# A change to a kernel

A Trainium2 kernel in raw Bass. Each change is traced through the code before it is run; then its result is given, and at the end why.

## The inputs

From the reference program:

~~~python
D_MODEL = 2048
BATCH = 1
SEQ = 256
DEPTH = 1
DEC_BATCH = 8
DEC_SEQ = 1
PAST_LEN = 2048
PAGE_SIZE = 128
D_MIX = D_MODEL
D_HGRN = D_MIX // 2
HGRN_DK = 128
HGRN_DV = 128
HGRN_HEADS = D_HGRN // HGRN_DV
D_FORGET = HGRN_HEADS * HGRN_DK
D_POOL = D_MIX - D_HGRN
POOL_WINDOWS = (2, 4, 8, 16)
N_POOL = len(POOL_WINDOWS)
D_PG = D_POOL // N_POOL
POOL_BUF = max(POOL_WINDOWS) - 1
D_IN = 2 * D_FORGET + 2 * D_HGRN + D_POOL
D_FF = -(-(8 * D_MODEL) // (3 * 256)) * 256
PLE_DIM = 256
CHUNK = 16
EPS = 1e-6
kernel_name = "hymba_hgrn2_multiscale_pool_decoder"
_drawn_inputs = setup_inputs
def setup_inputs(seed: int = 0) -> dict:
    key = jax.random.key(seed)
    ks = jax.random.split(key, 20)
    f32 = jnp.float32
    def nrm(k, shape, scale):
        return jax.random.normal(k, shape, f32) * scale
    def gain(k, shape):
        return 1.0 + 0.02 * jax.random.normal(k, shape, f32)
    return {
        'x_prompt': nrm(ks[0], (BATCH, SEQ, D_MODEL), 1.0),
        'x_sample': nrm(ks[1], (DEC_BATCH, DEC_SEQ, D_MODEL), 1.0),
        'state_hgrn': nrm(ks[2], (DEPTH, DEC_BATCH, HGRN_HEADS, HGRN_DK, HGRN_DV), 0.5),
        'state_pool': nrm(ks[3], (DEPTH, DEC_BATCH, POOL_BUF, D_POOL), 1.0),
        'p_prompt': nrm(ks[4], (DEPTH, BATCH, SEQ, PLE_DIM), 1.0),
        'p_sample': nrm(ks[5], (DEPTH, DEC_BATCH, DEC_SEQ, PLE_DIM), 1.0),
        'g_mix': gain(ks[6], (DEPTH, D_MODEL)),
        'w_in': nrm(ks[7], (DEPTH, D_MODEL, D_IN), D_MODEL ** -0.5),
        'lb_logits': nrm(ks[8], (DEPTH, D_FORGET), 0.5),
        'g_head': gain(ks[9], (DEPTH, HGRN_DV)),
        'w_pool': nrm(ks[10], (DEPTH, N_POOL, D_PG, D_PG), D_PG ** -0.5),
        'pool_scale': gain(ks[11], (DEPTH, D_POOL)),
        'w_out': nrm(ks[12], (DEPTH, D_MIX, D_MODEL), D_MIX ** -0.5),
        'g_ffn': gain(ks[13], (DEPTH, D_MODEL)),
        'w_gate_up': nrm(ks[14], (DEPTH, D_MODEL, 2 * D_FF), D_MODEL ** -0.5),
        'w_down': nrm(ks[15], (DEPTH, D_FF, D_MODEL), D_FF ** -0.5),
        'w_ple': nrm(ks[16], (DEPTH, PLE_DIM, D_MODEL), PLE_DIM ** -0.5),
        'g_ple': gain(ks[17], (DEPTH, D_MODEL)),
        'w_ple_gate': nrm(ks[18], (DEPTH, D_MODEL, D_MODEL), D_MODEL ** -0.5),
        'g_final': gain(ks[19], (D_MODEL,)),
    }
def setup_inputs(seed=0):
    import zlib
    import numpy as np
    out = dict(_drawn_inputs(seed))
    spreads = {}
    factors = {'g_head': 7.106, 'pool_scale': 5.444, 'g_ffn': 4.746, 'g_ple': 7.438, 'g_final': 2.91}
    for name, (base, spread) in spreads.items():
        noise = np.random.default_rng([zlib.crc32(name.encode()), seed]).standard_normal(out[name].shape)
        drawn = base * np.exp(spread * noise) if base else spread * noise
        out[name] = __import__('jax').numpy.asarray(drawn.astype(out[name].dtype))
    for name, factor in factors.items():
        out[name] = (out[name] * factor).astype(out[name].dtype)
    return out
~~~

## The kernel

This version passes the check below. Parts that the changes do not touch are left out, as marked.

~~~python
from contextlib import ExitStack
import numpy as np
import concourse.bass as bass
from concourse import mybir
ALU = mybir.AluOpType
ACT = mybir.ActivationFunctionType
F32 = mybir.dt.float32
F16 = mybir.dt.float16
U8 = mybir.dt.uint8
P = 128
D = 2048
KT = D // P
# ... lines 13 to 28 left out
TPG = COLS // P
RAW_SLOTS = 4
HL_SLOTS = 8
AHEAD = 4
WSCALE = 1024.0
NSCALE = 8.0
HSCALE = 0.25
# ... lines 36 to 38 left out
C_H = 1.0 / (WSCALE * HSCALE)
# ... lines 40 to 49 left out
class Stage:
    def __init__(self, prev, groups, bpg, closed=False, vstep=None, after_pad=0, dmas=1,
                 narrow=False, by_block=False, tpg=TPG):
        self.dmas, self.narrow = dmas, narrow
        self.groups, self.bpg, self.closed, self.after_pad = groups, bpg, closed, after_pad
# ... lines 55 to 61 left out
        self.b_end = self.b0 + groups * bpg
        self.v_end = self.v0 + groups * self.vstep
        closings = groups * (bpg if closed else 1)
# ... lines 65 to 67 left out
        self.l_end = [self.l0[s] + groups * self.per[s] * dmas for s in range(RAW_SLOTS)]
# ... lines 69 to 86 left out
    def one_tile(self, i):
        return self.narrow and isinstance(i, int) and i == self.groups - 1
# ... lines 89 to 106 left out
S_DOWN = Stage(S_FFN, D // 256, FT // 4, vstep=FT // 4 + 1, by_block=True, tpg=2)
S_GATE = Stage(S_DOWN, 4, 8, after_pad=1, narrow=True)
NBLOCKS = S_GATE.b_end
# ... lines 110 to 199 left out
def build(nc, io):
    with ExitStack() as ctx:
        def sb(name, shape, dt=F32):
            return ctx.enter_context(nc.sbuf_tensor(name, shape, dt))
        def sem(name):
            return ctx.enter_context(nc.semaphore(name))
# ... lines 206 to 220 left out
        h_all = hid[:, :].rearrange("p (k t) -> p k t", t=TOK)
# ... lines 222 to 246 left out
        y_blk = big[:, 5 * D // 2:5 * D // 2 + 12 * SEQ].rearrange("p (c m k f) -> p c m k f", c=3, m=8, f=32)
        y_rows = nc.dram_tensor("y_rows", (3, 32, 8, COLS), F32, kind="Internal").ap()
        h_smp, y_smp = (big[:, 2 * D + n * P:2 * D + (n + 1) * P] for n in range(2))
        pd_hi = big[:, 0:HEADS * TOK // 2].bitcast(F16).rearrange("p (k t) -> p k t", t=TOK)
        pd_lo = big[:, HEADS * TOK // 2:HEADS * TOK].bitcast(F16).rearrange("p (k t) -> p k t", t=TOK)
        scores = mix[:, 0:1024].rearrange("p (a h t) -> p a h t", a=2, h=4)
        k_end16 = mix[:, 1536:2560].bitcast(F16).rearrange("p (n h a d) -> p n h a d", n=2, h=4, a=2)
        v16 = mix[:, 2560:3584].bitcast(F16).rearrange("p (n h a v) -> p n h a v", n=2, h=4, a=2)
        sc16 = xe[:, 4160:5696].bitcast(F16).rearrange("p (n a h t) -> p n a h t", n=2, a=3, h=4)
        kv_smp = xe[:, 0:512].bitcast(F16).rearrange("p (s h j d) -> p s h j d", s=2, h=2, j=2)
        buf_tok = xe[0:NSAMP * POOL_BUF, 1024:2048]
        WPAD = 16
        win = [xe[:, 2048 + 544 * n:2592 + 544 * n].rearrange("p (h t) -> p h t", h=2) for n in range(2)]
        u_last = xe[0:POOL_BUF + NSAMP, 3136:4160]
        kv_wide = [xe[:, n:n + 1024].bitcast(F16).rearrange("p (s c r) -> p s c r", s=2, r=32) for n in (3136, 1024)]
        sb_sum = sb("sb_sum", [P, 8, NSAMP])
        state = sb("state", [P, 2, NSAMP, P])
        s16 = sb("s16", [P, 2, NSAMP, P], F16)
        t16 = mix[:, :].bitcast(F16).rearrange("p (h f q t) -> p h f q t", h=2, f=4, t=HALF_T)
        s_hi = (s16[:, 0], xe[:, 512:1024].bitcast(F16).rearrange("p (b v) -> p b v", b=NSAMP))
        s_lo = (s16[:, 1], mix[:, 3584:4096].bitcast(F16).rearrange("p (b v) -> p b v", b=NSAMP))
        q16 = sb("q16", [P, HEADS, NSAMP, 2], F16)
        s_final = sb("s_final", [P, 4, P])
        o_tok = sb("o_tok", [P, HEADS, 2, P])
        s_sum = [x.bitcast(F16).rearrange("p (f h q c) -> p f h q c", f=4, h=2, c=P)
                 for x in (state[:].rearrange("p h b v -> p (h b v)"), o_tok[:].rearrange("p h a v -> p (h a v)"))]
        gate_t = sb("gate_t", [P, TPG, TOK])
        a32 = sb("a32", [P, 2, TOK])
        tg32 = sb("tg32", [P, 2, TOK])
        dt16 = [x.bitcast(F16) for x in (mix[:, :], big[:, 2 * FFW:2 * FFW + 4 * TOK], spare[:, 660:660 + 4 * TOK])]
        dt16 += [s16[:].rearrange("p a b v -> p (a b v)")[:, 0:4 * TOK]]
        dt16 += [x.rearrange("p a t -> p (a t)").bitcast(F16) for x in (a32[:], tg32[:], gate_t[:, 0:2])]
        dt16 = [x.rearrange("p (h f q t) -> p h f q t", h=2, f=4, t=HALF_T) for x in dt16]
        ident = sb("ident", [P, P])
        ones = sb("ones", [P, P])
        ident16 = sb("ident16", [P, P], F16)
        masks = sb("masks", [P, MASKS], U8)
        rcnt = sb("rcnt", [P, 4, 16])
        win_sel = sb("win_sel", [NSAMP * POOL_BUF, 4, NSAMP])
        vec = sb("vec", [P, NVEC])
        gm8 = sb("gm8", [P, KT])
        gf8 = sb("gf8", [P, KT])
        gh8 = sb("gh8", [P, 1])
        ps8 = sb("ps8", [P, 8])
        lbt = sb("lbt", [P, 4, 8])
        nomlb = sb("nomlb", [P, 8])
        ss = sb("ss", [P, 3])
        rs = sb("rs", [P, 3])
        rt = sb("rt", [P, HEADS * 2])
        ss_o = sb("ss_o", [P, HEADS, 2])
        rs_o = sb("rs_o", [P, HEADS, 2])
        o_smp = sb("o_smp", [P, HEADS, NSAMP])
        o_sq = sb("o_sq", [P, HEADS, NSAMP])
# ... lines 300 to 306 stand in the diff
        ss10, rs10, nt10 = (gate_t[:, n, 0:2 + NSAMP] for n in range(3))
        sq_act, sq_dve = gate_t[:, 3, 0:2], gate_t[:, 3, 8:10]
        xs_sq = mix[:, 0:KT * NSAMP].rearrange("p (k b) -> p k b", b=NSAMP)
        xs_n = mix[:, KT * NSAMP:2 * KT * NSAMP].rearrange("p (k b) -> p k b", b=NSAMP)
        xs_ssq = mix[:, 2 * KT * NSAMP:2 * KT * NSAMP + NSAMP]
        idle16 = hi[:, HL_SLOTS - 1, 0:TOK]
        acc = ctx.enter_context(nc.psum_tensor("acc", [P, TPG, 512], F32))
        wrk = ctx.enter_context(nc.psum_tensor("wrk", [P, JOB_BANKS, 512], F32))
        es_bank = JOB["es"] % JOB_BANKS
        third = [wrk[:, (es_bank + n) % JOB_BANKS, :] for n in (1, 2)]
        class Sums:
            def __init__(self, half, last=False):
                self.pair = acc[:, 2 * half:2 * half + 2, 0:TOK]
                self.a, self.b, self.c = acc[:, 2 * half, :], acc[:, 2 * half + 1, :], third[half]
                self.p1, self.p5, self.p7 = (self.c[:, n * HALF_T:(n + 1) * HALF_T] for n in range(3))
                self.p2, self.p3, self.p6 = (self.a[:, n * HALF_T:(n + 1) * HALF_T] for n in range(3))
                self.p4 = self.b[:, 0:HALF_T]
                if last:
                    self.p6, self.p7 = self.p7, self.p6
        banks = [Sums(0), Sums(1)]
        last_banks = Sums(1, last=True)
        landed = [sem(f"landed{s}") for s in range(RAW_SLOTS)]
        hi_done, lo_done, used = sem("hi_done"), sem("lo_done"), sem("used")
        acc_done, acc_free = sem("acc_done"), sem("acc_free")
        gate_ready = sem("gate_ready")
        job_done = sem("job_done")
        drained = {"act": sem("drained_act"), "dve": sem("drained_dve")}
        x_in = [sem("x_in0"), sem("x_in1"), sem("x_in_smp")]
        id_in, c_in, v_in, p_in, buf_in = sem("id_in"), sem("c_in"), sem("v_in"), sem("p_in"), sem("buf_in")
        state_in = [sem("state_in0"), sem("state_in1")]
        state_out = [sem("state_out0"), sem("state_out1")]
        stored, buf_stored = sem("stored"), sem("buf_stored")
        const_ready, idle_ready, xq_ready, ns_ready = sem("const_ready"), sem("idle_ready"), sem("xq_ready"), sem("ns_ready")
        xs_ready, ns_hi = sem("xs_ready"), sem("ns_hi")
        x_blk_in, masks_ready, x_ready = sem("x_blk_in"), sem("masks_ready"), sem("x_ready")
        sq_ready, mean_ready, rstd_ready, xn_ready = sem("sq_ready"), sem("mean_ready"), sem("rstd_ready"), sem("xn_ready")
        n_hi_ready, n_ready, n_odd = sem("n_hi_ready"), sem("n_ready"), sem("n_odd")
        q16_ready, s_hi_ready, s_lo_ready = sem("q16_ready"), sem("s_hi_ready"), sem("s_lo_ready")
        lev_ready, tot_ready, zero_ready = sem("lev_ready"), sem("tot_ready"), sem("zero_ready")
        tok_hi, sc_ready = sem("tok_hi"), sem("sc_ready")
        sf_out = sem("sf_out")
        pool_ready, pd_hi_ready, pd_ready = sem("pool_ready"), sem("pd_hi_ready"), sem("pd_ready")
        mix_tmp, mix_hi, mix_ready = sem("mix_tmp"), sem("mix_hi"), sem("mix_ready")
        chain = sem("chain")
        esum_ready, hsq_ready, diag_ready = sem("esum_ready"), sem("hsq_ready"), sem("diag_ready")
        out_chain, ffn_chain, down_chain, gate_chain = (sem(n) for n in ("out_chain", "ffn_chain", "down_chain", "gate_chain"))
# ... lines 353 to 358 stand in the diff
        ff_ready, hg_ready, xn_o = sem("ff_ready"), sem("hg_ready"), sem("xn_o")
        t_ready, sum_ready, p1_ready, up_chain, ff_hi_ready = (
            sem(n) for n in ("t_ready", "sum_ready", "p1_ready", "up_chain", "ff_hi_ready"))
        down_sums, down_p1, h_ready, nh_ready = (sem(n) for n in ("down_sums", "down_p1", "h_ready", "nh_ready"))
        half_done = sem("half_done")
        named = {"used": used, "acc_done": acc_done}
        def ntmp(k):
            return (a32, tg32)[k % 4 // 2][:, k % 2, :]
        def y_bank(eng, name):
            eng.wait_ge(job_done, job_value(name))
            return wrk[:, JOB[name] % JOB_BANKS, :]
        def y_cols(c):
            return slice(Y_GROUPS[c][0] * P, (Y_GROUPS[c][-1] + 1) * P)
        def late_bank(n, cols):
            return n if cols is LATE_COLS else n - LATE_TILES[0]
        def wait_tile(eng, st, i, n, j=0):
            name, value = st.tile_done(i, n, j)
            eng.wait_ge(named[name], value)
        def rows(ap):
            return ap.rearrange("o (k p) n -> p (o k) n", p=P)
        w_in, w_out, w_ple, w_down, w_gate = (rows(io[n]) for n in ("w_in", "w_out", "w_ple", "w_down", "w_ple_gate"))
        w_gu = io["w_gate_up"].rearrange("o (k p) (s n) -> p (o k) s n", p=P, s=2)
        w_pool = io["w_pool"].rearrange("o g (k p) n -> p (o g) k n", p=P)
        def y_turns(queue, c):
            queue.wait_ge(y_turned, 2 * (c + 1))
            for q in range(4):
                dst = y_rows[c].rearrange("r m (k q f) -> q r (m k) f", q=4, f=32)[q]
                src = y_blk[32 * q:32 * q + 32, c].rearrange("r m k f -> r (m k) f")
                queue.dma_start(dst, src).then_inc(y_out[c], 16)
            queue.wait_ge(y_out[c], 16 * 4)
            for a in range(2):
                for m in range(4):
                    queue.dma_start(y_tok[32 * m:32 * m + 32, a, y_cols(c)], y_rows[c, :, 4 * a + m, :]).then_inc(y_in[c], 16)
        block = ctx.enter_context(nc.Block())
        @block.sync
        def _(sp):
            def load(st, i, j, src, first=False):
                if not first:
                    sp.wait_ge(lo_done, st.block(i, j) - st.raw_before(i, j) + 1)
                s = st.raw_slot(j)
                dst = raw[:, s, :]
                if st.dmas == 2:
                    dst = dst.rearrange("p (k s n) -> p k s n", k=BLOCK_KT, s=2)
                    for half in range(2):
                        sp.dma_start(dst[:, :, half, :], src[:, :, half, :]).then_inc(landed[s], 16)
                    return
                if len(src.shape) == 3:
                    dst = dst.rearrange("p (k n) -> p k n", k=src.shape[1])
                elif len(src.shape) == 4:
                    dst = dst.rearrange("p (g k n) -> p g k n", g=src.shape[1], k=src.shape[2])
                sp.dma_start(dst, src).then_inc(landed[s], 16)
            def std(w):
                return lambda i, j: w[:, 2 * j:2 * j + 2, bass.ds(i * COLS, COLS)]
# ... lines 412 to 417 left out
            for i in range(S_IN.groups):
# ... lines 419 to 433 left out
            with sp.Fori(0, S_FFN.groups) as i:
                for j in range(8):
                    load(S_FFN, i, j, gate_up(i, j))
            with sp.Fori(0, S_DOWN.groups) as i:
                for j in range(S_DOWN.bpg):
                    load(S_DOWN, i, j, w_down[:, 4 * j:4 * j + 4, bass.ds(i * 256, 256)])
            for j in range(8):
                load(S_GATE, 0, j, std(w_gate)(0, j))
            with sp.Fori(1, S_GATE.groups - 1) as i:
                for j in range(8):
                    load(S_GATE, i, j, std(w_gate)(i, j))
            for j in range(8):
                load(S_GATE, S_GATE.groups - 1, j, one_tile(w_gate)(S_GATE.groups - 1, j))
# ... lines 447 to 463 left out
        def _(pool):
# ... lines 465 to 484 left out
            def x_blocks(ns):
                for n in ns:
# ... lines 487 to 523 left out
        def _(act):
            def split(st, i, j, half=0):
                act.wait_ge(landed[st.raw_slot(j)], 16 * st.landed(i, j))
                b = st.block(i, j)
                if not (isinstance(b, int) and b < HL_SLOTS):
                    act.wait_ge(used, b - st.hl_before(i, j) + 1)
                nc.scalar.activation(hi[:, st.hl_slot(j, half), :], raw[:, st.raw_slot(j), :], ACT.Copy,
                                     scale=WSCALE).then_inc(hi_done, 1)
            def gates(st, i, ns, c, j=0, reuse=False):
                for n in ns:
                    if reuse:
                        act.wait_ge(acc_free, st.tile(i, n) - (TPG - 1))
                    wait_tile(act, st, i, n, j)
                    if st is S_IN and IN_KIND[i] == "f":
                        head, tail, smp = pieces(gate_t[:, n, :])
                        nc.scalar.activation(head, acc[:, n, 0:P], ACT.Sigmoid, scale=c)
                        nc.scalar.activation(backwards(tail), acc[:, n, P:SEQ], ACT.Sigmoid, scale=c)
                        nc.scalar.activation(smp, acc[:, n, SEQ:TOK], ACT.Sigmoid, scale=c).then_inc(gate_ready, 1)
                        continue
                    nc.scalar.activation(gate_t[:, n, :], acc[:, n, 0:TOK], ACT.Sigmoid, scale=c).then_inc(gate_ready, 1)
            def group(st, i, evac, nxt=None, between=None, done=AHEAD, late=0):
                for j in range(done, st.bpg):
                    split(st, i, j)
                    if between and j == AHEAD + 1:
                        between()
                if nxt is None:
                    for j in range(AHEAD - late):
                        split(st, i + 1, j)
                else:
                    for j in range(min(AHEAD, nxt.bpg)):
                        split(nxt, 0, j)
                evac()
                for j in range(AHEAD - late, AHEAD):
                    split(st, i + 1, j)
# ... lines 558 to 563 left out
            for a in range(2):
# ... lines 565 to 567 left out
                nc.scalar.activation(junk[:, 0:HALF_D], x_tok[:, a, 0:HALF_D], ACT.Square, accum_out=sq_act[:, a:a + 1])\
# ... lines 569 to 593 left out
            def evict_in(i):
                if i in IN_GATED:
                    if i in (3, 6):
                        act.wait_ge(acc_free, TPG * i)
                    gates(S_IN, i, range(TPG), C_N)
# ... lines 599 to 624 left out
            def quad_part(c, r):
# ... lines 626 to 644 left out
                elif r in (20, 21):
# ... lines 646 to 650 left out
                    for h in range(2):
                        for a in range(2):
                            nc.scalar.activation((a32, tg32)[h][:, a, 0:P], o_ps[:, h, a, :], ACT.Square, scale=C_T,
# ... lines 654 to 678 left out
            def mix_high(j):
                act.wait_ge(mix_tmp, j + 1)
                nc.scalar.activation(m_hi[:, 2 * j:2 * j + 2, 0:SEQ], (a32, tg32)[j % 2][:, :, 0:SEQ], ACT.Copy)\
# ... lines 682 to 688 left out
            def square_h(i):
                for n in range(TPG):
                    act.wait_ge(acc_free, S_OUT_P[i].tile(0, n) + 1)
                    act.wait_ge(out_chain, i * TPG + (n + 1))
                    nc.scalar.activation(gate_t[:, n, :], h_all[:, i * TPG + n, :], ACT.Square).then_inc(hsq_ready, 1)
# ... lines 694 to 741 left out
                    act.wait_ge(xn_ready, X_SCALED + k + 1)
                    nc.scalar.activation(n_hi[:, k, :], ntmp(k), ACT.Copy).then_inc(n_hi_ready, 1)
            for j in (6, 7):
                split(S_FFN0, 0, j)
            for j in range(AHEAD - 1):
                split(S_FFN, 0, j)
            gates(S_FFN0, 0, range(2), C_FFN)
            split(S_FFN, 0, AHEAD - 1)
            def ff_high(i):
                act.wait_ge(ffn_chain, i + 1)
                nc.scalar.activation(ff_hi[:, bass.ds(i * 2, 2), :], a32[:], ACT.Copy).then_inc(ff_hi_ready, 1)
            def ffn_group(i, nxt, i_nxt):
                split(S_FFN, i, 4)
                ff_high(i)
                for j in range(5, 8):
                    split(S_FFN, i, j)
                act.wait_ge(used, S_FFN.block(i, 3) + 1)
                for n in range(2):
                    nc.scalar.activation(gate_t[:, n, :], acc[:, n, 0:TOK], ACT.Sigmoid, scale=C_FFN).then_inc(gate_ready, 1)
                for j in range(AHEAD):
                    split(nxt, i_nxt, j)
                act.wait_ge(used, S_FFN.block(i, 7) + 1)
                nc.scalar.activation(comb[:, 0:HALF_T], banks[1].p1, ACT.Copy).then_inc(p1_ready, 1)
            with act.Fori(0, S_FFN.groups - 1) as i:
                ffn_group(i, S_FFN, i + 1)
            ffn_group(S_FFN.groups - 1, S_DOWN, 0)
            def next_high(i):
                act.wait_ge(h_ready, i + 1)
                at = bass.ds(i * 2, 2)
                nc.scalar.activation(n_hi[:, at, :], h_all[:, at, :], ACT.Copy, scale=HSCALE).then_inc(nh_ready, 1)
            def down_group(i, half, nxt, first=False):
                for j in range(4, S_DOWN.bpg):
                    split(S_DOWN, i, j, half)
                    if first and j == 4:
                        ff_high(S_FFN.groups)
                    if first and j == 5:
                        act.wait_ge(mean_ready, 5)
                        nc.scalar.activation(rstd_bc, rstd_bc, ACT.Sqrt).then_inc(rstd_ready, 1)
                    if not first and j == 7:
                        next_high(i - 1)
                for j in range(AHEAD):
                    if nxt is S_DOWN:
                        split(S_DOWN, i + 1, j, 1 - half)
                    else:
                        split(nxt, 0, j)
                if not first:
                    act.wait_ge(used, S_DOWN.block(i, S_DOWN.bpg - 1) + (1 if nxt is S_DOWN else 0))
                    nc.scalar.activation(comb[:, 0:HALF_T], banks[half].p1, ACT.Copy).then_inc(down_p1, 1)
            down_group(0, 0, S_DOWN, first=True)
            down_group(1, 1, S_DOWN)
            with act.Fori(1, S_DOWN.groups // 2 - 1) as i:
                down_group(i * 2, 0, S_DOWN)
                down_group(i * 2 + 1, 1, S_DOWN)
# ... lines 795 to 814 stand in the diff
            nc.scalar.activation(rs[:, 1:3], rs[:, 1:3], ACT.Sqrt).then_inc(rstd_ready, 1)
            late_sigmoid(2, LAST_COLS, 3)
            act.wait_ge(rs_final, 1)
            nc.scalar.activation(y_tok[:, 1, Y_LATE:], y_bank(act, "yp_3_1"), ACT.Copy, scale=rs[:, 1:2])\
                .then_inc(drained["act"], 1)
            nc.scalar.activation(y_smp, y_bank(act, "yq")[:, 0:P], ACT.Copy, scale=rs[:, 2:3]).then_inc(drained["act"], 1)
            late_sigmoid(3, LAST_COLS, 4)
            act.wait_ge(mean_ready, 7)
            nc.scalar.activation(rs[:, 0:1], rs[:, 0:1], ACT.Sqrt).then_inc(rstd_ready, 1)
            act.wait_ge(rs_final, 2)
            nc.scalar.activation(y_tok[:, 0, Y_LATE:], y_bank(act, "yp_3_0"), ACT.Copy, scale=rs[:, 0:1])\
                .then_inc(drained["act"], 1)
            act.wait_ge(drained["act"], drain_of("yp_3_0")[1])
            act.dma_start(io["y_prompt"][0, 0:P, Y_LATE:], y_tok[:, 0, Y_LATE:]).then_inc(stored, 16)
        @block.vector
        def _(dve):
            links = [0]
            stt, ts, tt = nc.vector.scalar_tensor_tensor, nc.vector.tensor_scalar, nc.vector.tensor_tensor
            def link(ins):
                if isinstance(ins, str):
                    dve.wait_ge(drained["dve"], drain_of(ins)[1])
                    return
                links[0] += 1
                ins.then_inc(chain, 1)
                dve.wait_ge(chain, links[0])
            def split(st, i, j, half=0):
                dve.wait_ge(hi_done, st.block(i, j) + 1)
                stt(lo[:, st.hl_slot(j, half), :], raw[:, st.raw_slot(j), :], WSCALE, hi[:, st.hl_slot(j, half), :],
                    ALU.mult, ALU.subtract).then_inc(lo_done, 1)
            def group(st, i, evac, nxt=None, between=None, done=AHEAD, late=0):
                later = [(st, i, j) for j in range(done, st.bpg)]
                later += [(st, i + 1, j) for j in range(AHEAD - late)] if nxt is None else \
                    [(nxt, 0, j) for j in range(min(AHEAD, nxt.bpg))]
                for n, s in enumerate(later):
                    split(*s)
                    if between:
                        between(n)
                evac()
                for j in range(AHEAD - late, AHEAD):
                    split(st, i + 1, j)
            def wait_job(name):
                dve.wait_ge(job_done, job_value(name))
            def newton(r, v, tmp):
                link(stt(tmp, r, -0.5, r, ALU.mult, ALU.mult))
                link(tt(tmp, tmp, v, ALU.mult))
                return stt(r, tmp, 1.5, r, ALU.add, ALU.mult)
            def token_rstd(name, n):
                ts(ss[:, 0:2], bank(name)[:, 0:2], 1.0 / D, EPS, ALU.mult, ALU.add)
                link(drain(ts(ss[0:NSAMP, 2:3], bank(name)[0:NSAMP, 2:3], 1.0 / D, EPS, ALU.mult, ALU.add), name))
                nc.vector.reciprocal(rs[:], ss[:]).then_inc(mean_ready, 1)
                dve.wait_ge(rstd_ready, n)
                return newton(rs[:], ss[:], rt[:, 0:3])
            def rstd_row(name, n):
                link(drain(ts(h_sq, bank(name)[:, 0:TOK], 1.0 / D, EPS, ALU.mult, ALU.add), name))
                nc.vector.reciprocal(rstd_bc, h_sq).then_inc(mean_ready, 1)
                dve.wait_ge(rstd_ready, n)
                return newton(rstd_bc, h_sq, tg32[:, 0, :])
# ... lines 872 to 887 left out
            x_s = h_all[:, :, SEQ:TOK]
# ... lines 889 to 1124 left out
            def mix_part(j):
# ... lines 1126 to 1128 left out
                stt((a32, tg32)[j % 2][:, :, 0:SEQ], bank(f"ot_{j}").rearrange("p (h t) -> p h t", h=2), gh8[:, 0:1],
                    sg_all[:, 2 * j:2 * j + 2, 0:SEQ], ALU.mult, ALU.mult).then_inc(mix_tmp, 1)
            def mix_low(j, done):
                dve.wait_ge(mix_hi, done)
                dve.wait_ge(mix_tmp, j + 1)
                drain(tt(m_lo[:, 2 * j:2 * j + 2, 0:SEQ], (a32, tg32)[j % 2][:, :, 0:SEQ],
# ... lines 1135 to 1146 left out
            def out_tiles(st, i):
                for n in range(TPG):
                    wait_tile(dve, st, 0, n)
                    h = h_all[:, i * TPG + n, :]
                    stt(h, acc[:, n, 0:TOK], C_N, h, ALU.mult, ALU.add).then_inc(acc_free, 1)
            def out_sums(i):
                for n in range(TPG):
                    dve.wait_ge(hsq_ready, i * TPG + (n + 1))
                    dve.wait_ge(out_chain, i * TPG + (TPG + n))
                    tt(h_ssq, h_ssq, gate_t[:, n, :], ALU.add).then_inc(out_chain, 1)
            for b in range(MIX_END):
# ... lines 1158 to 1232 left out
                if b in range(X_TURN_AT, X_TURN_AT + KT // 2):
                    ks = slice(2 * (b - X_TURN_AT), 2 * (b - X_TURN_AT) + 2)
                    dve.wait_ge(x_blk_in, 16 * 4 * (SEQ // 32))
                    nc.vector.transpose(h_all[:, ks, 0:SEQ], x_blk[:, ks, :]).then_inc(x_ready, 1)
                if b == POOL_AT + 2:
                    nc.vector.memset(h_ssq, 0.0).then_inc(out_chain, TPG)
# ... lines 1239 to 1249 left out
            for k in range(KT + 2):
                if k < KT:
# ... lines 1252 to 1257 left out
                    n_part = stt(ntmp(k), h_all[:, k, :], gf8[:, k:k + 1], bank("hb")[:, 0:TOK], ALU.mult, ALU.mult)
# ... lines 1259 to 1265 left out
            def gate_ffn(g):
                dve.wait_ge(gate_ready, g * 2 + (SIG_FFN + 2))
                stt(tg32[:], acc[:, 0:2, 0:TOK], C_FFN, gate_t[:, 0:2, :], ALU.mult, ALU.mult).then_inc(acc_free, 2)
            def evac_ffn0():
                gate_ffn(0)
                dve.wait_ge(acc_free, S_FFN0.tile(0, 2))
                for n in range(2):
                    wait_tile(dve, S_FFN0, 0, 2 + n)
                    last = stt(a32[:, n, :], acc[:, 2 + n, 0:TOK], C_FFN, tg32[:, n, :], ALU.mult, ALU.mult)
# ... lines 1275 to 1287 left out
            def up_ffn(i):
# ... lines 1289 to 1292 left out
                stt(a32[:], comb2, C_FFN, tg32[:], ALU.mult, ALU.mult).then_inc(ffn_chain, 1)
            def ff_low(i):
                dve.wait_ge(ff_hi_ready, i + 1)
                at = bass.ds(i * 2, 2)
                tt(ff_lo[:, at, :], a32[:], ff_hi[:, at, :], ALU.subtract).then_inc(ff_ready, 1)
# ... lines 1298 to 1365 left out
            def ffn_group(i, nxt, i_nxt, between=None):
# ... lines 1367 to 1381 left out
                for j in range(AHEAD):
                    split(nxt, i_nxt, j)
                    if between and j == 1:
                        between()
# ... lines 1386 to 1390 left out
            with dve.Fori(0, KT - 1) as i:
                ffn_group(i, S_FFN, i + 1, lambda: square_e(i + 1))
            with dve.Fori(KT - 1, S_FFN.groups - 1) as i:
                ffn_group(i, S_FFN, i + 1)
            ffn_group(S_FFN.groups - 1, S_DOWN, 0)
# ... lines 1396 to 1400 left out
            def next_low(i):
                dve.wait_ge(nh_ready, i + 1)
                at = bass.ds(i * 2, 2)
                stt(n_lo[:, at, :], h_all[:, at, :], HSCALE, n_hi[:, at, :], ALU.mult, ALU.subtract).then_inc(n_ready, 2)
# ... lines 1405 to 1421 left out
            def down_evac(i, half):
                h = h_all[:, bass.ds(i * 2, 2), :]
# ... lines 1424 to 1427 left out
            def first_evac():
                h = h_all[:, 0:2, :]
# ... lines 1430 to 1433 left out
            def last_evac():
                i = S_DOWN.groups - 1
                h = h_all[:, 2 * i:2 * i + 2, :]
                dve.wait_ge(down_p1, i)
                combine_last(last_banks, (i - 1) * 3)
                nc.vector.memset(h_ssq, 0.0)
                dve.wait_ge(acc_free, S_DOWN.tile(i, 2))
                stt(h, comb2, C_FF, h, ALU.mult, ALU.add).then_inc(h_ready, 1)
            def down_first():
                split(S_DOWN, 0, 4)
                ff_low(S_FFN.groups)
                split(S_DOWN, 0, 5)
                sum_of_e()
                for j in range(6, 10):
                    split(S_DOWN, 0, j)
                for f in range(2):
                    for n in range(len(T_LATE)):
                        token_sums_down(f, T_LATE, n)
                split(S_DOWN, 0, 10)
                split(S_DOWN, 1, 0, 1)
                for f in range(2, 4):
                    for n in range(len(T_LATE)):
                        token_sums_down(f, T_LATE, n)
                split(S_DOWN, 1, 1, 1)
                scale_e(0)
                for j in range(2, AHEAD):
                    split(S_DOWN, 1, j, 1)
            def down_group(i, half, nxt=None, evac=None):
                def sums(u, fs=range(3)):
                    for f in fs:
                        down_sum(i, half, u, f)
                def ahead(j):
                    if nxt:
                        split(nxt, 0, j)
                    else:
                        split(S_DOWN, i + 1, j, 1 - half)
                sums(0)
                split(S_DOWN, i, 4, half)
                if evac:
                    evac()
                else:
                    down_evac(i - 1, 1 - half)
                split(S_DOWN, i, 5, half)
                sums(1)
                for j in range(6, 9):
                    split(S_DOWN, i, j, half)
                sums(2, (0,))
                next_low(i - 1)
                split(S_DOWN, i, 9, half)
                sums(2, (1, 2))
                split(S_DOWN, i, 10, half)
                sums(3)
                ahead(0)
                scale_e(i)
                for j in range(1, AHEAD):
                    ahead(j)
            down_first()
            down_group(1, 1, evac=first_evac)
            with dve.Fori(1, S_DOWN.groups // 2 - 1) as i:
                down_group(i * 2, 0)
                down_group(i * 2 + 1, 1)
# ... lines 1495 to 1522 stand in the diff
                for n in range(2):
                    dve.wait_ge(hg_ready, c * TPG + (2 * n + 2))
                    of = h_all[:, c * TPG + 2 * n:c * TPG + 2 * n + 2, 0:SEQ].rearrange("p k (m f) -> p k m f", f=32)
                    to = y_blk[:, c, :, 2 * n:2 * n + 2, :].rearrange("p m k f -> p k m f")
                    nc.vector.transpose(to, of).then_inc(y_turned, 1)
            group(S_GATE, 0, lambda: (dve.wait_ge(e_ready, KT), evac_gate(0)),
                  between=lambda n: next_low(S_DOWN.groups - 1) if n == 1 else None)
            for i in range(1, S_GATE.groups - 1):
                group(S_GATE, i, lambda: evac_gate(i), between=lambda n: (gained(i - 1), turned(i - 1)) if n == 5 else None)
            last_gate = S_GATE.groups - 1
            def late_tile(n, cols, sig, at, summed):
                dve.wait_ge(tail_sig, sig)
                h, t, sq = tile_of(h_all, last_gate, n)[:, cols], tg32[:, 0, cols], h_sq[:, cols]
                stt(t, gate_t[:, n, cols], one(g_ple, last_gate, n), tile_of(e_all, last_gate, n)[:, cols],
                    ALU.mult, ALU.mult).then_inc(tail_chain, 1)
                dve.wait_ge(tail_chain, at + 1)
                tt(h, h, t, ALU.add).then_inc(tail_chain, 1)
                dve.wait_ge(tail_chain, at + 2)
                tt(sq, h, h, ALU.mult).then_inc(tail_chain, 1)
                if summed:
                    dve.wait_ge(tail_chain, at + 3)
                    tt(h_ssq[:, cols], h_ssq[:, cols], sq, ALU.add).then_inc(tail_chain, 1)
            def late_gain(n, toks):
                h = tile_of(h_all, last_gate, n)[:, toks]
                ts(h, h, one(g_fin, last_gate, n), None, ALU.mult).then_inc(hg_part, 1)
            def late_rstd(name, at, n, cols, value):
                v, r = ss[:, cols], rs[:, cols]
                wait_job(name)
                link(drain(ts(v, bank(name)[:, 0:n], 1.0 / D, EPS, ALU.mult, ALU.add), name))
                nc.vector.reciprocal(r, v).then_inc(mean_ready, 1)
                dve.wait_ge(rstd_ready, at)
                newton(r, v, rt[:, 0:n]).then_inc(rs_final, 1)
                dve.wait_ge(rs_final, value)
            def scaled(a, cols):
                ts(y_tok[:, a, cols], y_tok[:, a, cols], rs[:, a:a + 1], None, ALU.mult).then_inc(y_scaled, 1)
            split(S_GATE, last_gate, 4)
# ... lines 1559 to 1571 stand in the diff
            both = [x[:, SEQ:TOK].unsqueeze(2).to_broadcast([P, NSAMP, KT]) for x in (h_ssq, h_sq)]
            tt(smp_sums.rearrange("p (b k) -> p b k", k=KT), both[0], both[1], ALU.add).then_inc(tail_chain, 1)
            late_gain(2, slice(P, SEQ))
            dve.wait_ge(tail_chain, 6)
            late_gain(3, slice(P, SEQ))
            tt(h_smp.rearrange("p (b k) -> p b k", k=KT), h_all[:, :, SEQ:TOK].rearrange("p k b -> p b k"),
               g_fin.unsqueeze(1).to_broadcast([P, NSAMP, KT]), ALU.mult).then_inc(hg_part, 1)
            late_rstd("ya", 7, 2, slice(1, 3), 1)
            for c in range(len(Y_GROUPS)):
                dve.wait_ge(y_in[c], 16 * 8)
            scaled(1, slice(0, Y_EARLY))
            scaled(1, slice(Y_EARLY, Y_LATE))
            late_tile(2, LAST_COLS, 3, 8, True)
            late_gain(2, LAST_COLS)
            late_tile(3, LAST_COLS, 4, 12, False)
            late_gain(3, LAST_COLS)
            late_rstd("yb", 8, 1, slice(0, 1), 2)
            scaled(0, slice(0, Y_CUT))
            scaled(0, slice(Y_CUT, Y_LATE))
        @block.tensor
        def _(pe):
            mm = nc.tensor.matmul
            def first_block(small):
                for kk in range(BLOCK_KT):
                    pe.wait_ge(drained["dve"], drain_of(f"n1_{kk}")[1])
                    for n in range(TPG):
                        out, cols = acc[:, n, 0:TOK], slice(kk * COLS + n * P, kk * COLS + (n + 1) * P)
                        mm(out, hi[:, 0, cols], n_hi[:, kk, :], start=kk == 0, stop=False)
                        mm(out, hi[:, 0, cols], n_lo[:, kk, :], start=False, stop=False)
                        last = mm(out, lo[:, 0, cols], n_hi[:, kk, :], start=False, stop=False)
                        if kk:
                            next(small, None)
                last.then_inc(used, 1)
                for _ in small:
                    pass
            def stream(st, i, x_hi, x_lo, ready=None, layout=None, sigmoid_frees=False, woven=None, blocks=None):
                for j in range(blocks or st.bpg):
                    pe.wait_ge(lo_done, st.block(i, j) + 1)
                    if ready:
                        ready(j)
                    small = woven(j) if woven else iter(())
                    narrow = st.one_tile(i)
                    if st is S_IN and j == 0 and i == 0:
                        first_block(small)
                        continue
                    for n in (j // 2,) if narrow else range(TPG):
                        if j == 0 or st.closed or (narrow and j % 2 == 0):
                            t = st.tile(i, n, j)
                            if st is S_IN and IN_KIND[i - 1] == "f":
                                pe.wait_ge(gate_ready, TPG * IN_GATED.index(i - 1) + n + 1)
                            elif sigmoid_frees:
                                pe.wait_ge(gate_ready, t - (S_GATE.t0 - SIG_GATE) - (TPG - 1))
# ... lines 1624 to 1895 left out
            for i in range(1, S_IN.groups):
# ... lines 1897 to 1913 left out
            def token_sums(name, summed, value):
                out = job(name)
                pe.wait_ge(summed, value)
                for n in range(3):
                    m = P if n < 2 else NSAMP
                    last = mm(out[0:m, n:n + 1], h_ssq[:, n * P:n * P + m], ones[:, 0:1], start=True, stop=True)
# ... lines 1920 to 1979 left out
            with pe.Fori(0, S_FFN.groups) as i:
# ... lines 1981 to 2022 left out
            with pe.Fori(1, S_DOWN.groups // 2 - 1) as i:
                down_group(i * 2, 0)
                down_group(i * 2 + 1, 1)
            down_group(S_DOWN.groups - 2, 0)
            down_group(S_DOWN.groups - 1, 1, final=True)
            stream(S_GATE, 0, n_hi, n_lo, ready=lambda j: pe.wait_ge(n_ready, KT // 2 + 2 * j + 2))
            with pe.Fori(1, S_GATE.groups - 1) as i:
                stream(S_GATE, i, n_hi, n_lo, sigmoid_frees=True)
            last_gate = S_GATE.groups - 1
            stream(S_GATE, last_gate, n_hi, n_lo, sigmoid_frees=True, blocks=2 * LATE_TILES[0])
            def late_pass(n, cols, small):
                out = acc[:, late_bank(n, cols), cols]
                pe.wait_ge(gate_ready, SIG_GATE + last_gate * TPG + (n + 1 - TPG if cols is LATE_COLS else n - 1))
                for j in (2 * n, 2 * n + 1):
                    pe.wait_ge(lo_done, S_GATE.block(last_gate, j) + 1)
                    for kk in range(8):
                        kt, slot = 8 * (j % 2) + kk, S_GATE.hl_slot(j)
# ... lines 2040 to 2052 left out
            def late_sums():
                out = job("ya")
                pe.wait_ge(tail_chain, 8)
                for src in (h_ssq, h_sq):
                    mm(out[:, 0:1], src[:, P:SEQ], ones[:, 0:1], start=src is h_ssq, stop=src is h_sq)
# ... lines 2058 to 2060 left out
                for n, k in enumerate(range(12, 16)):
                    if k >= 14:
                        pe.wait_ge(hg_part, k - 13)
                    last = nc.tensor.transpose(out[:, n * P:(n + 1) * P], h_all[:, k, P:SEQ], ident[:])
# ... lines 2065 to 2074 left out
            def last_turns(ks):
                for k in ks:
                    last = nc.tensor.transpose(turns[:, (k - 12) * P:(k - 11) * P], h_all[:, k, 0:P], ident[:])
# ... lines 2078 to 2083 left out
            mm(sums[:, 0:1], h_ssq[:, LAST_COLS], ones[:, 0:1], start=True, stop=False)
# ... lines 2085 to 2088 left out
            mm(sums[:, 0:1], h_sq[:, LAST_COLS], ones[:, 0:1], start=False, stop=True).then_inc(job_done, 1)
# ... lines 2090 to 2128 left out
~~~

## The check

Each version is built for the chip and then run in the instruction-level simulator with its race detector on. The run must end, and the outputs must be finite and agree with the reference within bounds. A version can fail by a data race, a semaphore race, a deadlock, NaN or inf, wrong values, a read of memory that it has not written, or a refusal by the build. The simulator fills memory that was never written with NaN and refuses most reads of bytes that still belong to an earlier tile. The race detector takes semaphore waits and drains, with what follows from them, as order. Queue order serves between TensorE's matmuls and transposes, except in the row-tile case below; on another engine it does not order a compute instruction's write after an earlier compute instruction's read, whatever the distance. It also counts as data races, when nothing orders them, two engines on one PSUM bank and 32-partition quadrant, reads included; two matmuls from different row tiles of one tiling mode into one bank and quadrant; and two Pool instructions in which different Q7 cores both read or both write the same 16 partitions, the cores being counted from each operand's start partition. A wait on an engine's compute instruction covers its earlier compute instructions. Most reads of SBUF or PSUM bytes last written under another tensor's name are refused, padding included.

## Change 1, to the kernel above

~~~diff
--- before.py
+++ after.py
@@ -300,7 +300,7 @@
         o_ms = sb("o_ms", [P, HEADS, NSAMP])
         pt_hi = sb("pt_hi", [P, 2, TOK], F16)
         pt_lo = sb("pt_lo", [P, 2, TOK], F16)
-        h_sq, h_ssq = a32[:, 0, :], a32[:, 1, :]
+        h_sq, h_ssq, h_sq1 = a32[:, 0, :], a32[:, 1, :], tg32[:, 1, :]
         k_pack = a32[:].rearrange("p a t -> p (a t)")[:, 0:4 * P].rearrange("p (h t) -> p h t", h=4)
         rstd_bc, smp_sums = gate_t[:, TPG - 1, :], gate_t[:, 0, 0:P]
         diag, diag_smp = tg32[:, 0, 0:SEQ], tg32[0:NSAMP, 1, 0:NSAMP]
@@ -353,6 +353,7 @@
         e_rstd, e_ready, osq_ready, kv4_ready, xn_bc, rs_final = sem("e_rstd"), sem("e_ready"), sem("osq_ready"), sem("kv4_ready"), sem("xn_bc"), sem("rs_final")
         y_scaled = sem("y_scaled")
         y_turned = sem("y_turned")
+        gate_sq, gate_sum_done = sem("gate_sq"), sem("gate_sum_done")
         y_out, y_in = ([sem(f"{n}{c}") for c in range(3)] for n in ("y_out", "y_in"))
         tail_acc, tail_sig, tail_chain, hg_part = sem("tail_acc"), sem("tail_sig"), sem("tail_chain"), sem("hg_part")
         rs0_ready, xn_act, packed = sem("rs0_ready"), sem("xn_act"), sem("packed")
@@ -795,20 +796,27 @@
             down_group(S_DOWN.groups - 2, 0, S_DOWN)
             down_group(S_DOWN.groups - 1, 1, S_GATE)
             act.wait_ge(e_ready, KT)
-            group(S_GATE, 0, lambda: gates(S_GATE, 0, range(TPG), C_H), between=lambda: next_high(S_DOWN.groups - 1))
-            with act.Fori(1, S_GATE.groups - 1) as i:
-                group(S_GATE, i, lambda: gates(S_GATE, i, range(TPG), C_H, reuse=True))
+            def squares(i, ns=range(TPG)):
+                for n in ns:
+                    act.wait_ge(gate_chain, i * TPG + n + 1)
+                    if i or n >= 2:
+                        act.wait_ge(gate_sum_done, i * TPG + n - 1)
+                    nc.scalar.activation((h_sq, h_sq1)[n % 2], h_all[:, i * TPG + n, :], ACT.Square).then_inc(gate_sq, 1)
+            group(S_GATE, 0, lambda: (gates(S_GATE, 0, range(TPG), C_H), squares(0)), between=lambda: next_high(S_DOWN.groups - 1))
+            for i in range(1, S_GATE.groups - 1):
+                group(S_GATE, i, lambda: (gates(S_GATE, i, range(TPG), C_H, reuse=True), squares(i)))
             last = S_GATE.groups - 1
             def late_sigmoid(n, cols, value):
                 act.wait_ge(tail_acc, value)
                 src = acc[:, late_bank(n, cols), cols]
                 nc.scalar.activation(gate_t[:, n, cols], src, ACT.Sigmoid, scale=C_H).then_inc(tail_sig, 1)
-            split(S_GATE, last, 4)
-            split(S_GATE, last, 5)
+            for j in range(4, 7):
+                split(S_GATE, last, j)
             gates(S_GATE, last, (0,), C_H, reuse=True)
-            split(S_GATE, last, 6)
             split(S_GATE, last, 7)
+            squares(last, (0,))
             gates(S_GATE, last, (1,), C_H, reuse=True)
+            squares(last, (1,))
             late_sigmoid(2, LATE_COLS, 1)
             late_sigmoid(3, LATE_COLS, 2)
             act.wait_ge(mean_ready, 6)
@@ -1495,28 +1503,33 @@
             down_group(S_DOWN.groups - 2, 0)
             down_group(S_DOWN.groups - 1, 1, nxt=S_GATE)
             last_evac()
-            def gate_tile(i, n, summed=True):
+            def gate_tile(i, n):
                 dve.wait_ge(gate_ready, i * TPG + (SIG_GATE + n + 1))
+                if i or n:
+                    dve.wait_ge(gate_chain, i * TPG + n)
                 h = tile_of(h_all, i, n)
                 stt(tg32[:, 0, :], gate_t[:, n, :], one(g_ple, i, n), tile_of(e_all, i, n),
                     ALU.mult, ALU.mult).then_inc(acc_free, 1)
                 dve.wait_ge(acc_free, S_GATE.tile(i, n) + 1)
                 tt(h, h, tg32[:, 0, :], ALU.add).then_inc(gate_chain, 1)
-                dve.wait_ge(gate_chain, (i * TPG + n) * 3 + 1)
-                tt(h_sq, h, h, ALU.mult).then_inc(gate_chain, 1)
-                if summed:
-                    dve.wait_ge(gate_chain, (i * TPG + n) * 3 + 2)
-                    tt(h_ssq, h_ssq, h_sq, ALU.add).then_inc(gate_chain, 1)
+            def gate_sum(i, n):
+                dve.wait_ge(gate_sq, i * TPG + n + 1)
+                tt(h_ssq, h_ssq, (h_sq, h_sq1)[n % 2], ALU.add).then_inc(gate_sum_done, 1)
             def evac_gate(i):
-                for n in range(TPG):
+                gate_tile(i, 0)
+                gate_tile(i, 1)
+                for n in range(2, TPG):
+                    gate_sum(i, n - 2)
                     gate_tile(i, n)
+                gate_sum(i, 2)
+                gate_sum(i, 3)
             at, n = VEC_AT["g_ple"]
             g_ple = vec[:, at:at + n]
             gf = VEC_AT["g_final"][0]
             g_fin = vec[:, gf:gf + KT]
             def gained(i, ns=range(TPG)):
                 for n in ns:
-                    dve.wait_ge(gate_chain, (i * TPG + n) * 3 + 2)
+                    dve.wait_ge(gate_sq, i * TPG + n + 1)
                     h = tile_of(h_all, i, n)[:, 0:SEQ]
                     ts(h, h, one(g_fin, i, n), None, ALU.mult).then_inc(hg_ready, 1)
             def turned(c):
@@ -1559,13 +1572,15 @@
             gained(last_gate - 1)
             split(S_GATE, last_gate, 5)
             turned(last_gate - 1)
+            split(S_GATE, last_gate, 6)
             gate_tile(last_gate, 0)
-            split(S_GATE, last_gate, 6)
             split(S_GATE, last_gate, 7)
+            gate_tile(last_gate, 1)
+            gate_sum(last_gate, 0)
             gained(last_gate, (0,))
-            gate_tile(last_gate, 1)
+            gate_sum(last_gate, 1)
             gained(last_gate, (1,))
-            dve.wait_ge(gate_chain, (last_gate * TPG + 2) * 3)
+            dve.wait_ge(gate_sum_done, last_gate * TPG + 2)
             late_tile(2, LATE_COLS, 1, 0, True)
             late_tile(3, LATE_COLS, 2, 4, False)
             dve.wait_ge(tail_chain, 7)
~~~

### Trace

1. Hunks, in order.
 - Names: adds `h_sq1 = tg32[:, 1, :]` beside `h_sq = a32[:, 0, :]` and `h_ssq = a32[:, 1, :]`.
 - Semaphores: adds `gate_sq` and `gate_sum_done`.
 - ScalarE: adds `squares(i, ns)`, placed after `gates` in groups 0 to 2 and around the sigmoids of tiles 0 and 1 of the last group. The `Fori` over groups 1 and 2 becomes a Python `range`. The split of block 6 moves before the sigmoid of tile 0.
 - VectorE: `gate_tile` loses the square and the sum. `gate_chain` falls from 3 increments per tile to 1. `gate_sum` is new. `evac_gate` runs tiles 0, 1, then sum 0, tile 2, sum 1, tile 3, sum 2, sum 3. `gained` waits on `gate_sq`.
 - VectorE tail: split 6, tile 0, split 7, tile 1, sum 0, gained 0, sum 1, gained 1, then a wait on `gate_sum_done` of 14.

2. Counts (TPG = 4, four groups). `gate_chain` reaches 4i+n+1 after the add of tile (i, n), and `gate_sq` the same after its square. `gate_sum_done` reaches 4i+n+1 after its sum. The last group has two of each, so all end at 14. `dve.wait_ge(gate_sum_done, last_gate * TPG + 2)` asks for 12+2 = 14, which is reached. No printed wait outside the diff names `gate_chain`. Lines 2040 to 2128 of the PE program are partly left out, so an unseen user cannot be judged.

3. Is `tg32[:, 0, :]` rewritten while the earlier add still reads it? `gate_tile` waits `gate_chain >= i * TPG + n` before its `stt`. For tile (0, 1) that is 1, the add of tile 0; for (1, 2) it is 6, the add of (1, 1). The read-before-write pair is ordered by a semaphore. Inside a tile, the wait on `acc_free` covers the product before the add.

4. Does ScalarE square a finished `h`, and does the gain wait for that read? `squares` waits `gate_chain >= i * TPG + n + 1`, the add itself. `gained` waits `gate_sq >= i * TPG + n + 1`, so the in-place gain comes after both the add and the square. Both orders hold.

5. Are the two square buffers overwritten too early? Square (0, 2) rewrites `h_sq` after `gate_sum_done >= 1`, the sum of tile 0. Square (0, 3) rewrites `h_sq1` after 2, the sum of tile 1. Square (1, 0) waits for 3, the sum of (0, 2), the last reader of `h_sq`. Square (3, 1) waits for 12, the sum of (2, 3). Each bound names exactly the previous reader.

6. First use of `tg32[:, 1, :]` by `squares`: the wait on `gate_chain >= 2` covers earlier VectorE users. Earlier printed PE users precede the gate matmuls on the PE queue, and the sigmoids have already waited on those matmuls. SBUF fp32 operands are legal for an activation with Square, and the buffer is the existing one under its own name. No fault shows here.

7. Can the engines block each other? In group 0 ScalarE issues four sigmoids, then square 0, which needs only the add of tile 0. VectorE does adds 0 and 1 and then awaits square 0. Square 2 needs add 2 and sum 0, both issued before VectorE awaits square 2. In the last group square 0 needs add 0, which needs only sigmoid 0; then sigmoid 1 and add 1 follow. VectorE's block 6 split sits before tile 0, matching ScalarE's order. No cycle appears.

8. Next, the accumulator itself. `tt(h_ssq, h_ssq, (h_sq, h_sq1)[n % 2], ALU.add).then_inc(gate_sum_done, 1)` reads and writes `h_ssq`. The only wait ahead of it is `dve.wait_ge(gate_sq, i * TPG + n + 1)`. What orders one sum after the previous one?
 - Sum 0 to sum 1 of group 0: `gate_tile(0, 2)` stands between. Its `stt` is issued after sum 0, and the wait on `acc_free` for that `stt` covers sum 0. Ordered.
 - Sum 1 to sum 2: `gate_tile(0, 3)` does the same. Ordered.
 - Sum 2 to sum 3: `gate_sum(i, 2)` and `gate_sum(i, 3)` are adjacent. Sum 3 waits `gate_sq >= 4`. That increment comes from square 3, which waited `gate_chain >= 4` and `gate_sum_done >= 0*4+3-1 = 2`. Two is reached by sum 1; sum 2 raises it to 3. The add of tile 3 was issued before sum 2, so it says nothing about sum 2 either.

9. Could the wait on `gate_sq >= 4` carry the order indirectly? ScalarE's earlier squares 0 to 2 precede sum 2, and square 3 needs only sum 1, so it may finish before sum 2 starts. When sum 3 reaches its wait, the value may already be 4. No path from the completion of sum 2 exists.

10. Does VectorE's pipeline close it? The Trainium skill's VectorE page on DVE perf modes states that the DRAIN between operations does not make a same-engine read-after-write safe, and reports stale data in measured cases with no semaphore. Here sum 3 reads and rewrites all TOK columns that sum 2 has just written. The pair also contains a write after an earlier read, which VectorE queue order does not serve for the detector. The removed code had waits between consecutive sums: the next tile's `acc_free` and `gate_chain` waits. `out_sums` shows the needed kind of wait explicitly, with `dve.wait_ge(out_chain, i * TPG + (TPG + n))`.

11. Groups 1 and 2 repeat it: for i = 1, sum (1, 3) waits `gate_sq >= 8`, whose square waited `gate_sum_done >= 6`, while sum (1, 2) gives 7. Across groups, sum (i, 3) to sum (i+1, 0) is covered by the `acc_free` waits of the next tiles.

12. The tail has the same gap: sum (3, 0) makes 13, `gained(last_gate, (0,))` waits only `gate_sq >= 13`, and sum (3, 1) waits `gate_sq >= 14`. Square (3, 1) asked for `gate_sum_done >= 12`. Nothing asks for 13. The later wait for 14 does order `late_tile` after the sums, including its writes to `h_sq` and `tg32[:, 0, :]`.

13. Weighing: counts, buffer reuse and progress hold in the printed lines. The unordered pair on `h_ssq`, sums 2 and 3 of group 0, is met first and recurs in every full group and in the tail. It follows from the program's waits rather than from timing, so a race detector should report it before any value comparison. The forecast is a data race on VectorE's accumulator in SBUF.

Verdict before the run: it fails with a data race (chance of passing: 6 in 100).

### Result

The version failed with a data race.

~~~text
RaceCondition: Single-core race (core 0)
READ(a32) without proper synchronization with prior op WRITE(a32) which is DVE instruction #1459, but this READ is only synchronized with DVE instructions through #1458.
Prior Instruction I-4433 : DVE TensorTensor wait:S[gate_sq]>=3 out=[dt.float32@a32_set+264:[[528, 128], [1, 264]]] in=[dt.float32@a32_set+264:[[528, 128], [1, 264]], dt.float32@a32_set:[[528, 128], [1, 264]]] op=AluOpType.add  update:S[gate_sum_done]++1
Current Instruction I-4435 : DVE TensorTensor wait:S[gate_sq]>=4 out=[dt.float32@a32_set+264:[[528, 128], [1, 264]]] in=[dt.float32@a32_set+264:[[528, 128], [1, 264]], dt.float32@tg32_set+264:[[528, 128], [1, 264]]] op=AluOpType.add  update:S[gate_sum_done]++1
~~~

## Trying a fix

Steps 8 and 12 found it. I-4433, with `gate_sq` >= 3, is sum (0, 2); I-4435, with `gate_sq` >= 4, is sum (0, 3), which reads `h_ssq` at `a32`+264 too early. `gate_sum` must await its predecessor's `gate_sum_done`, which also mends the tail.

~~~diff
--- before.py
+++ after.py
@@ -1515,4 +1515,6 @@
             def gate_sum(i, n):
                 dve.wait_ge(gate_sq, i * TPG + n + 1)
+                if i or n:
+                    dve.wait_ge(gate_sum_done, i * TPG + n)
                 tt(h_ssq, h_ssq, (h_sq, h_sq1)[n % 2], ALU.add).then_inc(gate_sum_done, 1)
             def evac_gate(i):
~~~

Before sum (i, n) exactly 4i+n sums have been issued, so the new wait asks for their completion and cannot block: (0, 3) asks for 3, (3, 1) for 13. It orders every sum's read and rewrite of `h_ssq` after those of the sum before. The remaining risk is a fault hidden behind the first one, such as an unseen user of `gate_chain` or of `tg32[:, 1, :]` in left-out lines. The printed lines show none, so a pass is likely. Chance of passing: 87 in 100.

The patched version passed the check.

The run confirms that the added wait removes the race and that no second fault was hidden behind it in the simulator; the patched version was not run on a chip. It is a cure: sum 3 of each full group and the tail's second sum now await their predecessor, and only that overlap is given up. At the other sums the `acc_free` waits already gave this order. The same line mends the tail, so no other place is left.

## Why change 1 failed

The rule that decides the case is the checker's: a later VectorE instruction may read what an earlier one wrote only after a wait or a drain that covers the write. The Trainium skill's VectorE page agrees, since the DRAIN does not make a same-engine read-after-write safe. Before the change, the next tile's `acc_free` wait stood between consecutive sums.

Whether a chip would be harmed is unclear: the page measured stale data for `[P,1]` operands and for tail reads, not for a full-width add repeated over the same columns.

The trace in hindsight. The forecast of the trace was right, and steps 8 and 9 decided it. The counts 14, 6, 7 and 13 recompute correctly. The tail gap in step 12 is real by the printed lines; the failing run stopped before it, and the patched version closes it by waiting for 13. The pass also settles, for the checker, the buffer reuse and progress of steps 5 to 7. Step 6, on earlier PE users of `tg32[:, 1, :]`, rested partly on left-out lines.

To carry over. When work moved to another engine leaves adjacent read-modify-write adds on one VectorE accumulator, check that a wait or an explicit drain between two adds covers the first: for a wait, one on its own increment, or on that of a later VectorE compute instruction, as the `acc_free` waits are. A wait on the other engine's data covers, of VectorE's work, only what that engine's own waits cover, with what follows from them.
